# A change to a kernel

A Trainium2 kernel in raw Bass. Each change is traced through the code before it is run; then its result is given, and at the end why.

## The inputs

From the reference program:

~~~python
D_MODEL = 1024
BATCH = 1
SEQ = 2048
DEPTH = 1
HEAD_DIM = 64
ATTN_GROUPS = ((128, 1), (512, 4), (2048, 16))
N_ATTN_GROUPS = len(ATTN_GROUPS)
HEADS_PER_GROUP = 8
N_ATTN_HEADS = N_ATTN_GROUPS * HEADS_PER_GROUP
ATTN_OUT_WIDTH = HEADS_PER_GROUP * HEAD_DIM
QKV_WIDTH = 3 * N_ATTN_HEADS * HEAD_DIM
BLOCK = 128
REL_BUCKETS = 32
REL_MAX_DIST = 2048
SSM_WIDTH = D_MODEL // 2
SSM_GROUP = 16
SSM_GROUPS = SSM_WIDTH // SSM_GROUP
SSM_STATE = 64
IN_WIDTH = QKV_WIDTH + SSM_WIDTH + 2 * D_MODEL
N_EXPERTS = 32
TOP_K = 4
D_FF = D_MODEL
SWIGLU_LIMIT = 7.0
SWIGLU_ALPHA = 1.702
EPS = 1e-6
kernel_name = "hybrid_dilated_attn_s5_moe_block"
~~~

The reference program's inputs, by name, type and shape:

~~~text
x: float32 [1, 2048, 1024]
g_mix: float32 [1, 1024]
w_in: float32 [1, 1024, 7168]
q_gain: float32 [1, 3, 64]
k_gain: float32 [1, 3, 64]
rel_bias: float32 [32, 24]
ssm_a_re: float32 [1, 32, 64]
ssm_a_im: float32 [1, 32, 64]
ssm_log_dt: float32 [1, 32]
ssm_b_re: float32 [1, 32, 64, 16]
ssm_b_im: float32 [1, 32, 64, 16]
ssm_c_re: float32 [1, 32, 16, 64]
ssm_c_im: float32 [1, 32, 16, 64]
ssm_d: float32 [1, 512]
w_glu: float32 [1, 512, 512]
b_glu: float32 [1, 512]
w_attn_proj: float32 [1, 512, 1024]
w_ssm_proj: float32 [1, 512, 1024]
w_out: float32 [1, 1024, 1024]
g_ffn: float32 [1, 1024]
w_router: float32 [1, 1024, 32]
b_router: float32 [1, 32]
w_gate_up: float32 [1, 32, 1024, 2048]
b_gate_up: float32 [1, 32, 2048]
w_down: float32 [1, 32, 1024, 1024]
b_down: float32 [1, 32, 1024]
~~~

## The kernel

This version passes the check below. Parts that the changes do not touch are left out, as marked.

~~~python
import math
from contextlib import ExitStack
import numpy as np
import concourse.bass as bass
from concourse import mybir
ALU = mybir.AluOpType
ACT = mybir.ActivationFunctionType
AX = mybir.AxisListType
F32 = mybir.dt.float32
F32R = mybir.dt.float32r
I32 = mybir.dt.int32
U32 = mybir.dt.uint32
ds = bass.ds
P = 128
# ... lines 15 to 18 left out
DH = 64
GROUPS = ((128, 1), (512, 4), (2048, 16))
HG = 8
AW = HG * DH
NFT = AW // P
# ... lines 24 to 31 left out
RW = DH + 2
SW = 512
SG, SC, SN = 32, 16, 64
PAIRS = SG // 2
TS = 16
NC = S // TS
# ... lines 38 to 52 left out
class Tools:
    used = []
# ... lines 55 to 57 left out
    def sb(self, name, shape, dt=F32):
        return self.ctx.enter_context(self.nc.sbuf_tensor(f"{self.tag}_{name}", list(shape), dt))
    def ps(self, name, shape=(P, 512), dt=F32):
        return self.ctx.enter_context(self.nc.psum_tensor(f"{self.tag}_{name}", list(shape), dt))
# ... lines 62 to 67 left out
        Tools.used = Tools.used + self.taken
# ... lines 69 to 71 left out
        self.cleared, Tools.used = Tools.used, []
    def sems(self, names):
        return [self.sem(n) for n in names.split()]
# ... lines 75 to 86 left out
def make_constants(nc, ident, upper, ones):
    with ExitStack() as ctx:
        t_ = Tools(nc, ctx, "cst")
        filled, made = t_.sems("filled made")
        with nc.Block() as block:
            @block.gpsimd
            def _(pool):
                pool.memset(ident[:, :], 0.0).then_inc(filled, 1)
# ... lines 95 to 97 left out
                pool.affine_select(out=ident[:, :], in_=ident[:, :], compare_op=ALU.not_equal, fill=1.0, base=0,
# ... lines 99 to 102 left out
def project(nc, x, g_row, w_in, ident, ssm, rel_bias, onehot, prm, rho, s5_d, rows_d, rep_d, u_d, qkv_d, gate_d,
# ... lines 104 to 114 left out
    BP = 4
# ... lines 116 to 182 left out
]
# ... lines 184 to 208 left out
    with ExitStack() as ctx:
        t_ = Tools(nc, ctx, "prj")
# ... lines 211 to 224 left out
        hss, hms, hrms, hrstd = (t_.sb(n, [P, 2, HG]) for n in ("hss", "hms", "hrms", "hrstd"))
        pt = [t_.ps(f"t{h}") for h in range(2)]
        po = [t_.ps(f"p{n}") for n in range(6)]
# ... lines 228 to 231 left out
        u_lead, map_lead = t_.sems("u_lead map_lead")
        (g_in, ss_ready, ms_ready, rms_ready, rstd_ready, h_ready, turned, high_ready, low_ready, wh_ready, wl_ready,
         w_free, mm, act_done, dve_done, gated, q_done, summed, sq_ready, hss_ready, hms_ready, hrms_ready,
         hrstd_ready) = t_.sems(
            "g_in ss_ready ms_ready rms_ready rstd_ready h_ready turned high_ready low_ready wh_ready wl_ready "
            "w_free mm act_done dve_done gated q_done summed sq_ready hss_ready hms_ready hrms_ready hrstd_ready")
        (sum_in, sum_step, sum_ready, sum_out, comb_ready, comb_out, a12_out, blk_step, blk_sum, blk_high,
         blk_ready) = t_.sems("sum_in sum_step sum_ready sum_out comb_ready comb_out a12_out blk_step blk_sum blk_high blk_ready")
        tab_out = [t_.sem(f"tab_out{z}") for z in range(2)]
        zeroed, pads_out = t_.sems("zeroed pads_out")
        (prm_in, dt_ready, step, decay_known, rho_ready, tab_ready, hot_in, negated, rows_mm, rows_saved,
         rows_out, rep_out) = t_.sems("prm_in dt_ready step decay_known rho_ready tab_ready hot_in negated rows_mm rows_saved "
                             "rows_out rep_out")
        cpad_out = [t_.sem(f"cpad_out{z}") for z in range(2)]
        (c_in, step_p, blocks_ready, cpad_ready, inm_ready, in_turned, first_mm, inT_saved, first_saved, inT_out,
         first_out, step_f) = t_.sems("c_in step_p blocks_ready cpad_ready inm_ready in_turned first_mm inT_saved first_saved inT_out "
# ... lines 248 to 260 left out
        rel = xt[0][0:BUCKETS + 1, 0:NG * HG]
        hot = [t[0:BUCKETS + 1, at:at + STEPS_W] for t, at in ((xt[0], 128), (xt[1], 0), (xt[1], 512))]
        rows = [t[0:HG, at:at + STEPS_W] for t, at in ((xt[2], 0), (xt[2], 512), (gb, 0))]
# ... lines 264 to 281 left out
        def splits_at(g):
            x, j = divmod(g, NJ)
# ... lines 284 to 291 left out
        with nc.Block() as block:
            @block.gpsimd
            def _(pool):
# ... lines 295 to 303 left out
                def row_sums(n):
                    xl, xu, z = xt
                    lo, hi = slice(0, AW), slice(AW, D)
# ... lines 307 to 357 left out
            def _(sp):
                def load_slice(s):
                    x, kk = divmod(s, KH)
# ... lines 361 to 371 left out
                def load_x(n):
# ... lines 373 to 376 left out
                    else:
                        pair, upper = divmod(n - 2 * NJ, 2)
# ... lines 379 to 387 left out
                def store_rows_of(n):
                    xl, xu, z = xt
                    lo, hi = slice(0, AW), slice(AW, D)
# ... lines 391 to 394 left out
                def store_row_sums(n):
                    xl, xu, z = xt
                    lo, hi = slice(0, AW), slice(AW, D)
# ... lines 398 to 449 left out
                def store_rows():
                    sp.wait_ge(rows_saved, NG)
                    for g in range(NG):
                        sp.dma_start(rows_d[g * HG:(g + 1) * HG, :], rows[g]).then_inc(rows_out, 16)
# ... lines 454 to 528 left out
            def _(pe):
                def turn(b):
                    pe.wait_ge(h_ready, b + 1)
                    for h in range(2):
                        if b:
                            pe.wait_ge(low_ready, 2 * (b - 1) + h + 1)
                        for k in range(4):
                            last = pe.transpose(pt[h][:, k * P:(k + 1) * P],
                                                xt[b % XR][:, (4 * h + k) * P:(4 * h + k + 1) * P], ident[:, :])
                        last.then_inc(turned, 1)
                def turn_block(i):
# ... lines 540 to 542 left out
                    for k in range(4):
                        last = pe.transpose(pt[i % 2][:, k * P:(k + 1) * P], src[:, k * P:(k + 1) * P], ident[:, :])
                    last.then_inc(turned, 1)
                def pair(p):
# ... lines 547 to 550 left out
                    for k in range(KT):
                        for r in range(2):
                            n = 2 * k + r
                            last = pe.transpose(pt[0][:, n * P:(n + 1) * P], inm[z][:, r, k * P:(k + 1) * P], ident[:, :])
# ... lines 555 to 564 left out
                for g in range(NSTEP):
                    x, j = divmod(g, NJ)
# ... lines 567 to 579 left out
                    for kk in range(KH):
# ... lines 581 to 586 left out
                        if mats[q][0] == GATE:
                            cols = slice(j * P, (j + 1) * P)
                            pairs = ((w[:, cols], h[:, kk, :]), (w[:, cols], l[:, kk, :]), (wlow[:, cols], h[:, kk, :]))
                        else:
                            toks = slice(j * P, (j + 1) * P)
                            pairs = ((h[:, kk, toks], w), (h[:, kk, toks], wlow), (l[:, kk, toks], w))
                        for n, (lhs, rhs) in enumerate(pairs):
                            last = pe.matmul(bank(g)[:, :], lhs, rhs, start=(start and kk == 0 and n == 0),
                                             stop=(kk == KH - 1 and n == 2), skip_group_check=True)
# ... lines 596 to 603 left out
                    if g == at(BIAS, 8):
                        pe.wait_ge(negated, 1)
                        pe.wait_ge(low_ready, NB1)
                        for n in range(NG):
                            if n == 2:
                                pe.wait_ge(rows_saved, 1)
                            pe.matmul(pt[n % 2][0:HG, 0:STEPS_W], rel[:, n * HG:(n + 1) * HG], hot[n], start=True,
                                      stop=True).then_inc(rows_mm, 1)
            @block.scalar
            def _(act):
# ... lines 614 to 626 left out
                def high(i):
# ... lines 628 to 633 left out
                def split(s):
                    act.wait_ge(raw_in[s % RAW], 16 * (s // RAW) + 16)
                    if s >= RING:
                        x, kk = divmod(s - RING, KH)
# ... lines 638 to 642 left out
                def sum_high(n):
                    o, kks = SUMMED[n // 2][0], slice(n % 2 * 2, n % 2 * 2 + 2)
# ... lines 645 to 707 left out
                high(0)
                high(1)
# ... lines 710 to 713 left out
                high(2)
                high(3)
                left = list(range(len(outs)))
                for g in range(NSTEP + 4):
# ... lines 718 to 720 left out
                    if g in TILE_AT:
                        b = TILE_AT[g]
                        high(2 * b)
                        high(2 * b + 1)
# ... lines 725 to 734 left out
                    if g in block_at:
                        high(block_at[g])
# ... lines 737 to 750 left out
            def _(dve):
                tt, tsc, stt = dve.tensor_tensor, dve.tensor_scalar, dve.scalar_tensor_tensor
                def mean(b):
                    z = slice(b % 2, b % 2 + 1)
# ... lines 755 to 761 left out
                def normalise(b):
                    z = slice(b % 2, b % 2 + 1)
# ... lines 764 to 770 left out
                def low(i):
                    half, o, j = blocks_[i]
                    part = (slice(None), slice(None), slice(j * P, (j + 1) * P))
# ... lines 774 to 789 left out
                def head_means(g):
                    if g in out_of and out_of[g] in q_no:
                        i = q_no[out_of[g]]
                        dve.wait_ge(sq_ready, i + 1)
                        dve.tensor_reduce(hss[:, i % 2, :], sq[:, :].rearrange("p (h d) -> p h d", h=HG), AX.X,
                                          ALU.add).then_inc(hss_ready, 1)
                        dve.wait_ge(hss_ready, i + 1)
                        tsc(hms[:, i % 2, :], hss[:, i % 2, :], 1.0 / DH, EPS, ALU.mult, ALU.add).then_inc(hms_ready, 1)
                def head_scales(g):
                    if g in out_of and out_of[g] in q_no:
# ... lines 800 to 804 left out
                        heads = ot[e % OR][:, :].rearrange("p (h d) -> p h d", h=HG)
                        tt(heads, heads, hrstd[:, i % 2, :].unsqueeze(2).to_broadcast([P, HG, DH]),
                           ALU.mult).then_inc(q_done, 1)
                go_blk = Steps(dve, blk_step)
                def sum_op(n):
                    o, x, y, op = SUMMED[n // 8]
                    part, what = ((0, 0), (0, 1), (0, 2), (1, 0), (1, 1), (1, 2), (0, 3), (1, 3))[n % 8]
                    kks = slice(part * 2, part * 2 + 2)
# ... lines 813 to 829 left out
                go = Steps(dve, step)
# ... lines 831 to 847 left out
                def maps():
                    t4 = vv[8:12]
                    one, two = slice(0, PAIRS), slice(PAIRS, 2 * PAIRS)
# ... lines 851 to 939 left out
                def table(b):
                    ct, sn = tabs[b % 2]
                    q = slice(b * BP, (b + 1) * BP)
# ... lines 943 to 961 left out
                def bias_rows():
                    for g in range(NG):
                        dve.wait_ge(rows_mm, g + 1)
                        dve.tensor_copy(rows[g], pt[g % 2][0:HG, 0:STEPS_W]).then_inc(rows_saved, 1)
                def blocks(p):
                    for h in range(2):
                        rows, cols = slice(SN * h, SN * (h + 1)), slice(SC * h, SC * (h + 1))
                        dve.tensor_copy(bblk[p % 2][rows, 0, cols], br[rows, p, :]).then_inc(blocks_ready, 1)
                        tsc(bblk[p % 2][rows, 1, cols], bi[rows, p, :], -1.0, None, ALU.mult).then_inc(blocks_ready, 1)
                def save_pair(p):
# ... lines 972 to 978 left out
                    tt(skip, ident[0:2 * SC, 0:SC], ident[0:2 * SC, SC:2 * SC], ALU.add)
# ... lines 980 to 997 left out
                low(0)
                low(1)
# ... lines 1000 to 1003 left out
                low(2)
                low(3)
                making_maps, making_tables = maps(), tables()
                for g in range(NSTEP + 3):
# ... lines 1008 to 1010 left out
                    if g in TILE_AT:
                        b = TILE_AT[g]
                        low(2 * b)
                        low(2 * b + 1)
# ... lines 1015 to 1021 left out
                    if g in block_at:
                        low(block_at[g])
# ... lines 1024 to 1044 left out
def s5(nc, u_d, ident, rho, s5_d, y_out, loads, early, rows0):
    tab_d, cpad_d, inT_d, first_d = s5_d
    BP = 4
    NB = PAIRS // BP
# ... lines 1049 to 1051 left out
    with ExitStack() as ctx:
        t_ = Tools(nc, ctx, "s5")
# ... lines 1054 to 1069 left out
        ps_t = t_.ps("t", (P, 4, P))
        ps_x = [t_.ps(f"x{z}", (P, 2, 2, NC)) for z in range(2)]
        ps_y = [t_.ps(f"y{z}", (P, 2, W)) for z in range(2)]
        ps_o = [t_.ps(f"o{z}", (P, 4, NC)) for z in range(2)]
        next_in, half_ordered = t_.sems("next_in half_ordered")
        tok_in = [None] + [t_.sem(f"tok_in{f}") for f in range(1, NB)]
        tab_in, map_in, cpad_in, f_in, y_stored = ([t_.sem(f"{n}{z}") for z in range(2)] for n in (
            "tab_in", "map_in", "cpad_in", "f_in", "y_stored"))
        (ordered, zeroed, u_turned, u8_ready, x_mm, x_saved, step_v, rotated, scanned, st_ready, y_mm, y_saved, o_turned,
         o_saved) = t_.sems(
            "ordered zeroed u_turned u8_ready x_mm x_saved step_v rotated scanned st_ready y_mm y_saved o_turned "
            "o_saved")
        with nc.Block() as block:
            @block.sync
            def _(sp):
                tokens = u_d.rearrange("(p j) c -> p j c", j=TS)
                def load_tok(f):
                    cols = slice(f * P, (f + 1) * P)
                    sp.dma_start(tok[:, :, cols], tokens[:, :, cols]).then_inc(tok_in[f], 16)
                def load_maps(b):
                    q = slice(b * BP, (b + 1) * BP)
# ... lines 1091 to 1104 left out
                def load_outputs(b):
                    q = slice(b * BP, (b + 1) * BP)
# ... lines 1107 to 1114 left out
                def store(b):
                    sp.wait_ge(o_saved, 4 * (b + 1))
# ... lines 1117 to 1124 left out
                for b in range(2, NB):
                    load_maps(b)
                for b in range(2, NB):
# ... lines 1128 to 1133 left out
                for b in range(NB):
                    store(b)
                sp.wait_ge(next_in, 16 * len(loads))
                for z in range(2):
                    sp.wait_ge(y_stored[z], 16 * NB // 2)
            @block.gpsimd
            def _(pool):
# ... lines 1141 to 1154 left out
                for b in range(1, NB):
                    order(b)
            @block.tensor
            def _(pe):
                def turn_inputs(p):
                    b, q = divmod(p, BP)
# ... lines 1161 to 1166 left out
                    for h in range(2):
                        for k in range(KT):
                            steps = ust[b % 2][:, 2 * q + h, k * JT:(k + 1) * JT, :]
                            last = pe.transpose(ps_t[:, 2 * h + k, :], steps.rearrange("p j c -> p (j c)"), ident[:, :])
                    last.then_inc(u_turned, 1)
                def chunk_states(p):
                    b, q = divmod(p, BP)
# ... lines 1174 to 1183 left out
                    for r in range(2):
                        for h in range(2):
                            rows = slice(SN * h, SN * (h + 1))
# ... lines 1187 to 1219 left out
                def turn_outputs(b):
                    pe.wait_ge(y_saved, BP * b + BP)
                    for n in range(4):
                        i = 4 * b + n
                        if i >= 2:
                            pe.wait_ge(o_saved, i - 1)
                        for j in range(4):
                            last = pe.transpose(ps_o[i % 2][:, j, :], tok[:, 4 * n + j, b * P:(b + 1) * P], ident[:, :])
# ... lines 1228 to 1230 left out
                for b in range(NB):
# ... lines 1232 to 1234 left out
                    if b + 2 < NB:
                        forward(b + 2)
                turn_outputs(NB - 1)
            @block.scalar
            def _(act):
                def save_inputs(p):
                    b, q = divmod(p, BP)
# ... lines 1242 to 1265 left out
                for b in range(NB):
                    save_outputs(b)
                    if b + 2 < NB:
                        forward(b + 2)
            @block.vector
            def _(dve):
                tt, stt = dve.tensor_tensor, dve.scalar_tensor_tensor
                go = Steps(dve, step_v)
                def scan(b):
                    z = b % 2
                    ct, sn = tab[z][:, 0, :, :], tab[z][:, 1, :, :]
                    q = slice(b * BP, (b + 1) * BP)
# ... lines 1278 to 1288 left out
                    tt(z_in[:, 0, :, :], rt[0], rt[1], ALU.add)
                    go(tt(z_in[:, 1, :, :], rt[2], rt[3], ALU.subtract))
                    dve.tensor_tensor_scan(flat(z_out), flat(decay), flat(z_in), 0.0, ALU.mult, ALU.add).then_inc(scanned, 1)
                    dve.wait_ge(scanned, b + 1)
                    re, im = z_out[:, 0, :, :], z_out[:, 1, :, :]
                    for t, x, w in ((rt[0], re, ct), (rt[1], im, sn), (rt[2], im, ct)):
                        tt(t, x, w, ALU.mult)
                    go(tt(rt[3], re, sn, ALU.mult))
                    if b >= 2:
                        dve.wait_ge(y_mm, BP * (b - 1))
                    n = NC - 1
                    for h in range(2):
                        rows = slice(SN * h, SN * (h + 1))
                        tt(st[z][rows, h, 0, :, 1:], rt[0][rows, :, 0:n], rt[1][rows, :, 0:n], ALU.subtract)
                        last = stt(st[z][rows, h, 1, :, 1:], rt[2][rows, :, 0:n], -1.0, rt[3][rows, :, 0:n], ALU.mult,
                                   ALU.subtract)
                    go(last)
                    dve.sem_inc(st_ready, 1)
                def flat(t):
                    return t[:, :, :, :].rearrange("p r q n -> p (r q n)")
                def save_yT(b):
                    if b >= 2:
                        dve.wait_ge(y_stored[b % 2], 16 * (b // 2))
                    for n in range(4):
                        i = 4 * b + n
                        dve.wait_ge(o_turned, i + 1)
                        dve.tensor_copy(yT[b % 2][:, :].rearrange("p (n j) -> p j n", j=TS)[:, 4 * n:4 * n + 4, :],
                                        ps_o[i % 2][:, :, :]).then_inc(o_saved, 1)
                for b in range(2):
                    scan(b)
                for b in range(NB):
                    if b + 2 < NB:
                        scan(b + 2)
                    save_yT(b)
def bucket_onehot():
    hot = np.zeros((BUCKETS + 1, len(GROUPS), STEPS_W), np.float32)
    exact = BUCKETS // 2
    for g, (window, dilation) in enumerate(GROUPS):
        steps = 2 * P - 1 - np.arange(STEPS_W)
        inside = (steps >= 0) & (steps <= window // dilation)
        dist = np.clip(steps, 0, None) * dilation
        far = exact + (np.log(np.maximum(dist, 1).astype(np.float32) / exact) / np.log(MAX_DIST / exact)
                       * (BUCKETS - exact)).astype(np.int32)
        bucket = np.where(dist < exact, dist, np.minimum(far, BUCKETS - 1))
        hot[bucket[inside], g, np.nonzero(inside)[0]] = 1.0
        hot[BUCKETS, g] = np.where(inside, 0.0, MASKED)
    return hot
def shifted_bias(rep_d, g):
    return bass.AP(rep_d.tensor, rep_d.offset + g * HG * STEPS_W + P - 1,
                   [[len(GROUPS) * HG * STEPS_W - 1, P], [STEPS_W, HG], [1, 2 * P]])
def attention(nc, qkv_d, gains, rep_d, ident, pieces, spare, early, rows0, y_src, att_d):
    NB, PR = 6, 3
    AO = 4
    blocks = [(0, b * P, 1, b == 0) for b in range(NT)]
    blocks += [(1, b * 4 * P + r, 4, b == 0) for r in range(4) for b in range(NT // 4)]
    blocks += [(2, r, 16, True) for r in range(16)]
    NBL = len(blocks)
    PB = HG // 2
    NU = NBL * PB
    with ExitStack() as ctx:
        t_ = Tools(nc, ctx, "att")
        bias = [early[:, :].rearrange("p (h s) -> p h s", h=HG)]
        bias += [t_.sb(f"bias{g}", [P, HG, 2 * P]) for g in range(1, len(GROUPS))]
        blk = [rows0[:, :].rearrange("p (i n) -> p i n", i=3)]
        blk += [spare[:, r * 3 * AW:(r + 1) * 3 * AW].rearrange("p (i n) -> p i n", i=3) for r in range(NB - 1)]
        qz = [t_.sb(f"qz{z}", [P, HG, P]) for z in range(2)]
        kT = [t_.sb(f"kT{z}", [P, NFT, 2 * P]) for z in range(2)]
# ... lines 1356 to 1374 stand in the diff
            return n < NBL and not blocks[n][3]
        kept = [sum(goes_on(m + 1) for m in range(n)) for n in range(NBL + 1)]
        with nc.Block() as block:
            @block.sync
            def _(sp):
                def load(n):
                    g, row, step, _ = blocks[n]
                    if n >= NB:
                        sp.wait_ge(pv_mm, PB * (n - NB + 2))
                    sp.dma_start(blk[n % NB][:, :, :], qkv_d[g, row:row + (P - 1) * step + 1:step, :, :]).then_inc(
                        blk_in[n % NB], 16)
                def load_bias(g):
                    sp.dma_start(bias[g][:, :, :], shifted_bias(rep_d, g)).then_inc(bias_in[g], 16)
                for n in range(1, NB - 1):
                    load(n)
                for g in range(1, len(GROUPS)):
                    load_bias(g)
                for n in range(NBL):
                    if n + NB - 1 < NBL:
                        load(n + NB - 1)
                    if n % 2 == 0 and n // 2 < len(pieces):
                        r = n // 2
                        if r >= PR:
                            sp.wait_ge(low, r - PR + 1)
                        sp.dma_start(raw[r % PR][:, :], pieces[r][0]).then_inc(raw_in[r % PR], 16)
                    if n == NT + 1:
# ... lines 1401 to 1407 stand in the diff
                for z in range(AO):
                    sp.wait_ge(ao_out[z], 16 * len(range(z, NBL, AO)))
            @block.gpsimd
            def _(pool):
                for z in range(2):
                    pool.memset(qz[z][:, :, :], 0.0).then_inc(zeros, 1)
                t_.clear_used(pool)
                for n in range(NBL):
                    if goes_on(n + 1):
                        pool.wait_ge(k_ready, n + 1)
                        if n:
                            pool.wait_ge(s_mm, PB * n)
                        pool.tensor_copy(kT[(n + 1) % 2][:, :, 0:P], kT[n % 2][:, :, P:2 * P]).then_inc(k_kept, 1)
                    if n % 2 and n // 2 < len(pieces):
                        r = n // 2
                        _, h, l = pieces[r]
                        pool.wait_ge(raw_in[r % PR], 16 * (r // PR) + 16)
                        pool.tensor_copy(h, raw[r % PR][:, :]).then_inc(high, 1)
                        pool.wait_ge(high, r + 1)
                        pool.tensor_tensor(l, raw[r % PR][:, :], h.bitcast(F32), ALU.subtract).then_inc(low, 1)
            @block.tensor
            def _(pe):
                def turn_q(n):
                    if n:
                        pe.wait_ge(blk_in[n % NB], 16 * (n // NB) + (16 if n % NB else 0))
                        pe.wait_ge(k_ready, n)
                    for f in range(NFT):
                        last = pe.transpose(qk[:, f, :], blk[n % NB][:, 0, f * P:(f + 1) * P], ident[:, :])
                    last.then_inc(q_turned, 1)
                def turn_k(n):
                    pe.wait_ge(q_ready, 2 * n + 2)
                    for f in range(NFT):
                        last = pe.transpose(qk[:, f, :], blk[n % NB][:, 1, f * P:(f + 1) * P], ident[:, :])
                    last.then_inc(k_turned, 1)
                def scores(u):
                    n, j = divmod(u, PB)
                    off = first(n)
                    if j == 0:
# ... lines 1446 to 1455 stand in the diff
                    n = u // PB
                    pe.wait_ge(p_ready, 2 * u + 2)
                    if u >= 2:
                        pe.wait_ge(pt_ready, u - 1)
                    for e in range(2):
                        for k in range(first(n) // P, 2):
                            last = pe.transpose(tb[u % 2][:, e, k * P:(k + 1) * P], pp[u % 3][:, e, k * P:(k + 1) * P],
                                                ident[:, :])
                    last.then_inc(t_mm, 1)
                def values(u):
# ... lines 1466 to 1493 stand in the diff
                act.wait_ge(zeros, 2)
                def save_q(n):
                    act.wait_ge(q_turned, n + 1)
                    for e in range(2):
                        rows = slice(DH * e, DH * e + DH)
                        act.activation(qz[n % 2][rows, e:HG:2, :], qk[rows, :, :], ACT.Copy).then_inc(q_ready, 1)
                def probabilities(u):
                    n, j = divmod(u, PB)
                    off = first(n)
                    for e in range(2):
                        h = 2 * j + e
                        act.wait_ge(s_read, 2 * u + e + 1)
                        if e == 0 and u >= 3:
# ... lines 1507 to 1525 stand in the diff
                                         ALU.mult).then_inc(gain_ready, 1)
                dve.wait_ge(gain_ready, 1)
                def save_k(n):
                    g = blocks[n][0]
                    dve.wait_ge(k_turned, n + 1)
                    dve.tensor_scalar(kT[n % 2][:, :, P:2 * P], qk[:, :, :], gains[1][:, g:g + 1], None,
                                      ALU.mult).then_inc(k_ready, 1)
                def add_bias(u):
                    n, j = divmod(u, PB)
                    off = first(n)
                    if j == 0 and n and blocks[n][0] != blocks[n - 1][0]:
                        dve.wait_ge(bias_in[blocks[n][0]], 16)
                    if j == 0 and n >= AO:
                        dve.wait_ge(ao_out[n % AO], 16 * (n // AO))
                    dve.wait_ge(s_mm, u + 1)
                    if u >= 3:
# ... lines 1542 to 1548 stand in the diff
                    off = first(u // PB)
                    dve.wait_ge(t_mm, u + 1)
# ... lines 1551 to 1564 stand in the diff
    NO = D // P
    NG = len(GROUPS)
    COMBINE_AT, TURN_AT, SPLIT_AT = ((2, 3, 4, 5), (0, 1, 3, 4)), ((3, 4, 5, 6), (1, 3, 4, 5)), (1, 0)
    GLU_AT = {2: (0, 1), 4: (2, 3)}
    GATED_AT, LOAD_AT = (3, 5), ((2, 3, 4, 5), (1, 2, 4, 5))
    GR, MR, OB = 3, 3, 4
    with ExitStack() as ctx:
        t_ = Tools(nc, ctx, "mix")
        ring = [t_.sb(f"ring{r}", [P, 2, CH]) for r in range(GR)]
        gh, gl, wsh, wsl, wah, wal = weights
        a_at, c_at, m_at = KA * CH, KA * CH + 2 * NG * HG * RW, KA * CH + 2 * NG * HG * RW + 2 * AW
        y = early[:, :].rearrange("p (k n) -> p k n", k=KA)
        yh, yl, ah, al = ([t_.sb(f"{n}{z}", [P, KA, CH], F32R) for z in range(2)] for n in ("yh", "yl", "ah", "al"))
        sg = [spare[:, z * CH:(z + 1) * CH] for z in range(2)]
        mx = [rows0[:, r * CH:(r + 1) * CH] for r in range(MR)]
        tb = [t_.sb(f"tb{z}", [P, CH]) for z in range(2)]
        bg = t_.sb("bg", [P, KA])
        a = [[spare[:, a_at + n * HG * RW:a_at + (n + 1) * HG * RW].rearrange("p (h w) -> p h w", h=HG)
              for n in range(z * NG, (z + 1) * NG)] for z in range(2)]
        low, den, rden = ([spare[:, at + z * HG:at + (z + 1) * HG] for z in range(2)]
                          for at in (2 * CH + 2 * HG * n for n in range(3)))
        dif, wgt, part = ([spare[:, at + z * NG * HG:at + (z + 1) * NG * HG].rearrange("p (g h) -> p g h", g=NG)
                           for z in range(2)] for at in (2 * CH + 6 * HG + 2 * NG * HG * n for n in range(3)))
        comb, (m1, m2) = ([spare[:, at + n * AW:at + (n + 1) * AW] for n in range(2)] for at in (c_at, m_at))
        pg = [t_.ps(f"g{z}") for z in range(2)]
        pt = [t_.ps(f"t{z}", (P, NFT, P)) for z in range(2)]
        po = [t_.ps(f"o{z}") for z in range(OB)]
        ring_in = [t_.sem(f"ring_in{r}") for r in range(GR)]
        a_in = [t_.sem(f"a_in{z}") for z in range(2)]
        mx_out = [t_.sem(f"mx_out{r}") for r in range(MR)]
        (bg_in, y_in, yh_ready, yl_ready, glu_mm, sig, gated, y2h_ready, y2l_ready, step, added,
         dif_ready, w_ready, combined, turned, ah_ready, al_ready, mm, weighed_a, weighed_b, mx_ready, wo_in) = t_.sems(
            "bg_in y_in yh_ready yl_ready glu_mm sig gated y2h_ready y2l_ready step added "
            "dif_ready w_ready combined turned ah_ready al_ready mm weighed_a weighed_b mx_ready wo_in")
        with nc.Block() as block:
            @block.sync
            def _(sp):
                def load_gates(t):
                    c, o = divmod(t, NO)
                    r = t % GR
                    if t >= GR:
                        sp.wait_ge(weighed_a, t - GR + 1)
                        sp.wait_ge(weighed_b, t - GR + 1)
                    sp.dma_start(ring[r][:, :, :], gate_d[:, o:2 * NO:NO, c * CH:(c + 1) * CH]).then_inc(ring_in[r], 16)
                def load_y(c):
                    sp.wait_ge(y2l_ready, KA * c)
                    sp.dma_start(y[:, :, :], yT_d[:, :, c * CH:(c + 1) * CH]).then_inc(y_in, 16)
                def load_att(n):
                    if n >= 2:
                        sp.wait_ge(combined, n - 1)
                    for g in range(NG):
                        sp.dma_start(a[n % 2][g][:, :, :].rearrange("p h w -> p (h w)"),
                                     att_d[g, n * P:(n + 1) * P, :]).then_inc(a_in[n % 2], 16)
                def store(t):
                    c, o = divmod(t, NO)
                    sp.wait_ge(mx_ready, t + 1)
                    sp.dma_start(mixed_d[:, o, c * CH:(c + 1) * CH], mx[t % MR][:, :]).then_inc(mx_out[t % MR], 16)
                load_att(0)
                load_att(1)
                sp.dma_start(bg[:, :], b_glu).then_inc(bg_in, 16)
                for t in range(GR):
                    load_gates(t)
                load_att(2)
                load_att(3)
                load_y(1)
                load_att(4)
                load_att(5)
# ... lines 1632 to 1658 left out
            def _(pe):
                def turn(n):
# ... lines 1661 to 1663 left out
                    for f in range(NFT):
                        last = pe.transpose(pt[n % 2][:, f, :], comb[n % 2][:, f * P:(f + 1) * P], ident[:, :])
# ... lines 1666 to 1782 left out
            def _(dve):
# ... lines 1784 to 1796 left out
                chain = Steps(dve, step)
                def compare(n):
                    z = n % 2
                    dve.wait_ge(a_in[z], 16 * NG * (n // 2) + 16 * NG)
                    m = [x[:, :, DH] for x in a[z]]
                    chain(tt(low[z][:, :], m[0], m[1], ALU.min))
                    chain(tt(low[z][:, :], low[z][:, :], m[2], ALU.min))
                    for g in range(NG):
                        last = tt(dif[z][:, g, :], low[z][:, :], m[g], ALU.subtract)
                    last.then_inc(dif_ready, 1)
                def combine(n):
                    z = n % 2
                    dve.wait_ge(w_ready, n + 1)
                    for g in range(NG):
                        last = tt(part[z][:, g, :], wgt[z][:, g, :], a[z][g][:, :, DH + 1], ALU.mult)
# ... lines 1812 to 1815 left out
                    chain(tt(part[z][:, :, :], wgt[z][:, :, :], rden[z][:, :].unsqueeze(1).to_broadcast([P, NG, HG]),
                             ALU.mult))
                    def weighted(dst, g):
                        return tt(dst[:, :].rearrange("p (h d) -> p h d", h=HG), a[z][g][:, :, 0:DH],
                                  part[z][:, g, :].unsqueeze(2).to_broadcast([P, HG, DH]), ALU.mult)
# ... lines 1821 to 1828 left out
                def save(n):
                    part_ = (slice(None), slice(None), slice(n % NBLK * P, (n % NBLK + 1) * P))
# ... lines 1831 to 1892 left out
def route(nc, x, mixed_d, w, early, g_row, w_router, b_router, ident, upper, ones, acc_d, h2_d, slots_d,
          table_d):
    with ExitStack() as ctx:
        t_ = Tools(nc, ctx, "rt")
# ... lines 1897 to 1918 left out
        both, upto, before, above = (t_.sb(n, [P, NK, NE]) for n in ("both", "upto", "before", "above"))
# ... lines 1920 to 1924 left out
        po = [[t_.ps(f"o{z}{h}") for h in range(2)] for z in range(2)]
        pt = [t_.ps(f"t{h}") for h in range(2)]
        pl, pr = t_.ps("l"), t_.ps("r")
# ... lines 1928 to 1931 left out
        (wh_ready, wl_ready, mh_ready, ml_ready, c_in, iot, mm, x1_ready, step, ms_ready, rms_ready, h2_ready, turned, h2T_ready, lg_mm, ex_in,
         ex_ready, mask_ready, rank_mm, rank_read, pay_ready, pay_free, sc_out, cnt_mm, fin, tab_out) = t_.sems(
            "wh_ready wl_ready mh_ready ml_ready c_in iot mm x1_ready step ms_ready rms_ready h2_ready turned h2T_ready lg_mm ex_in "
            "ex_ready mask_ready rank_mm rank_read pay_ready pay_free sc_out cnt_mm fin tab_out")
        rows = lambda ap, t: ap[ds(t * P, P), :]
        with nc.Block() as block:
# ... lines 1938 to 2009 left out
            def _(pe):
# ... lines 2011 to 2025 left out
                def turn(t, z):
                    pe.wait_ge(h2_ready, t + 3)
                    for h in range(2):
                        if h == 0:
                            pe.wait_ge(h2T_ready, 2 * t + 2)
                        for k in range(4):
                            last = pe.transpose(pt[h][:, k * P:(k + 1) * P],
                                                h2[z][:, (4 * h + k) * P:(4 * h + k + 1) * P], ident[:, :])
# ... lines 2034 to 2092 left out
            def _(dve):
# ... lines 2094 to 2148 left out
                def tile(i, z, more):
                    t = 2 * i + z
                    chain = Steps(dve, step, FRONT + PER * t)
# ... lines 2152 to 2161 left out
                normalise(0, 0, 0, Steps(dve, step), True)
# ... lines 2163 to 2169 left out
                choose(NT - 1, 1, Steps(dve, step, FRONT + PER * (NT - 1)))
                chain = Steps(dve, step, PER * NT)
# ... lines 2172 to 2222 left out
def experts(nc, ident, w_gu, b_gu, w_down, b_down, h2_d, acc_d, slots_d, table_d):
# ... lines 2224 to 2226 left out
    with ExitStack() as ctx:
        t_ = Tools(nc, ctx, "ex")
# ... lines 2229 to 2248 left out
        down = [t_.ps(f"d{n}") for n in range(B6)]
        gu = [t_.ps(f"g{j}") for j in range(2)]
        wg_in = [t_.sem(f"wg_in{r}") for r in range(RAW)]
        wd_in = [t_.sem(f"wd_in{r}") for r in range(RAW)]
        (tab_in, sl0_in, b_in, bd_in, wgh_ready, wgl_ready, wdh_ready, wdl_ready, gu_mm, down_mm, gu_read, act_ready, gate_read, sig,
         part_ready, lower, prod, at_step, turned, xh_ready, xl_ready, sl_in, g_in, cur_ready, b_ready, y_ready, y_scaled, y_out,
         y_free, pos_ready, lim_in, inside_ready, rows_in, rows_high, rows_split, own_ready, chosen_ready) = t_.sems(
# ... lines 2256 to 2281 left out
        with nc.Block() as block:
# ... lines 2283 to 2398 left out
            def _(pe):
                pe.sem_inc(down_mm, 1)
                ends = numbers(pe)
                def turn(i, b, nb, size=LARGE):
                    g, h = divmod(b, 2)
                    if b >= 2 and size is not None and not four_banks(size):
                        pe.wait_ge(xl_ready, B6 * i + b - 1)
                    for k in range(4):
                        last = pe.transpose(turn_bank(b, size)[:, k * P:(k + 1) * P],
                                            xg[:, g, (4 * h + k) * P:(4 * h + k + 1) * P], ident[:, :])
# ... lines 2409 to 2432 left out
                def add_row(out, m, cols):
                    pe.matmul(out[0:m, :], chosen[:, 0:m], biases_[:, cols], start=False, stop=False)
                def down_product(i, f, g, ng, size):
# ... lines 2436 to 2443 left out
                    for h in range(2):
                        out, cols = down[2 * g + h], slice(h * 512, (h + 1) * 512)
                        if stacked(g, size):
                            for m, w in ((P, wdh), (P // 2, wdl)) if f == 0 else ((P // 2, wdl), (P, wdh)):
                                if f == NF - 1 and m == P and picked(size):
                                    add_row(out, P // 2, cols)
                                last = pe.matmul(out[0:m, :], ath[z][:, g * P:g * P + m], w[z][:, cols],
                                                 start=(f == 0 and m == P), stop=(f == NF - 1 and m == P))
                            continue
                        for a, w in ((ath, wdh), (ath, wdl), (atl, wdh)):
                            if f == NF - 1 and a is atl and picked(size):
                                add_row(out, P, cols)
                            last = pe.matmul(out[:, :], a[z][:, g * P:(g + 1) * P], w[z][:, cols],
# ... lines 2457 to 2489 left out
            def _(act):
# ... lines 2491 to 2504 left out
                def save_x(i, nb, size=LARGE):
                    for b in range(nb):
                        g, h = divmod(b, 2)
# ... lines 2508 to 2516 left out
                def weigh(i, size):
# ... lines 2518 to 2520 left out
                    for b in (2, 3, 0, 1):
                        g, h = divmod(b, 2)
# ... lines 2523 to 2529 left out
                def tile(i, size):
# ... lines 2531 to 2539 left out
                    for f in range(NF):
# ... lines 2541 to 2551 left out
                        di, nf = divmod(f + 2, NF)
                        split_gate_up(i + di, nf, 2 * NF * i + 2 * f + 2)
                        di, nf = divmod(f + 1, NF)
# ... lines 2555 to 2570 left out
            def _(dve):
# ... lines 2572 to 2576 left out
                tsc(biases_[2 * NE:, :], ident[2 * NE:, 0:1].to_broadcast([P - 2 * NE, D]), 0.0, None,
# ... lines 2578 to 2590 left out
                def save_x(i, nb, size=LARGE):
                    for b in range(nb):
                        g, h = divmod(b, 2)
                        part = (slice(None), slice(4 * h, 4 * h + 4), slice(g * P, (g + 1) * P))
# ... lines 2595 to 2597 left out
                def tile(i, size):
                    nb = 2 * -(-size // P)
                    w, tail = slice(0, size), (nb // 2 - 1) * P
# ... lines 2601 to 2645 left out
                def add_lower(i, nb, size):
                    for b in range(nb - 2, nb):
                        g, h = divmod(b, 2)
                        cols = slice(h * 512, (h + 1) * 512)
                        dve.wait_ge(lower, 2 * i + h + 1)
                        stt(y[0:P // 2, g, cols], down[b][P // 2:P, :], cur[0:P // 2, g, 1:2].bitcast(F32),
                            y[0:P // 2, g, cols], ALU.mult, ALU.add).then_inc(y_ready, counts_for(b, nb))
                def add_bias(i, nb, size):
# ... lines 2654 to 2656 left out
                    for b in range(nb):
                        g, h = divmod(b, 2)
                        cols = slice(h * 512, (h + 1) * 512)
                        if stacked(g, size):
                            tt(y[0:P // 2, g, cols], down[b][0:P // 2, :], bd[0:P // 2, cols], ALU.add).then_inc(lower, 1)
                        else:
                            tt(y[:, g, cols], down[b][:, :], bd[:, cols], ALU.add).then_inc(y_ready, counts_for(b, nb))
                    if stacked(nb // 2 - 1, size):
                        for b in range(nb - 2, nb):
                            g, h = divmod(b, 2)
                            cols = slice(h * 512, (h + 1) * 512)
                            dve.wait_ge(lower, 2 * i + h + 1)
                            tt(y[0:P // 2, g, cols], down[b][P // 2:P, :], y[0:P // 2, g, cols],
# ... lines 2670 to 2679 left out
def hybrid_layer(nc, a, acc_d):
    Tools.used = []
# ... lines 2682 to 2685 left out
    att_d = scratch("att_d", [len(GROUPS), S, HG * RW])
    yT_d = scratch("yT_d", [P, SW // P, S])
    mixed_d = scratch("mixed_d", [P, KD, S])
    rows_d = scratch("rows_d", [len(GROUPS) * HG, STEPS_W])
    rep_d = scratch("rep_d", [P, len(GROUPS) * HG * STEPS_W])
# ... lines 2691 to 2697 left out
    with ExitStack() as outer:
        keep = Tools(nc, outer, "k")
        ident, upper, ones = (keep.sb(n, [P, P]) for n in ("ident", "upper", "ones"))
        make_constants(nc, ident, upper, ones)
        with ExitStack() as over:
# ... lines 2703 to 2706 left out
            project(nc, a["x"], a["g_mix"], a["w_in"], ident,
# ... lines 2708 to 2712 left out
            loads = [(rows0[:, :].rearrange("p (i n) -> p i n", i=3), qkv_d[0, 0:P, :, :]),
                     (early[:, :].rearrange("p (h s) -> p h s", h=HG), shifted_bias(rep_d, 0))]
            loads += [(dst[DH * h:DH * (h + 1), :], src) for h in range(2)
                      for dst, src in zip(gains, (a["q_gain"], a["k_gain"]))]
            s5(nc, u_d, ident, rho, s5_d, yT_d, loads, early, rows0)
            spare = Tools(nc, over, "wo").sb("spare", [P, KD * D])
            with ExitStack() as ctx:
# ... lines 2720 to 2727 left out
                attention(nc, qkv_d, gains, rep_d, ident, pieces, spare, early, rows0, yT_d[:, :, 0:CH], att_d)
                mix(nc, ident, yT_d, att_d, gate_d, weights, a["b_glu"], a["w_out"], spare, early, rows0,
                    a["x"][0:P, :], mixed_d)
            route(nc, a["x"], mixed_d, spare[:, :].rearrange("p (k n) -> p k n", k=KD), early, a["g_ffn"], a["w_router"], a["b_router"], ident,
                  upper, ones, acc_d, h2_d, slots_d, table_d)
        experts(nc, ident, a["w_gu"], a["b_gu"], a["w_down"], a["b_down"], h2_d, acc_d, slots_d, table_d)
# ... lines 2734 to 2742 left out
def kernel(x, g_mix, w_in, q_gain, k_gain, rel_bias, ssm_a_re, ssm_a_im, ssm_log_dt, ssm_b_re, ssm_b_im, ssm_c_re,
# ... lines 2744 to 2748 left out
    slots = np.zeros((SLOTS, 2), np.int32)
# ... lines 2750 to 2776 left out
~~~

## The check

Each version is built for the chip and then run in the instruction-level simulator with its race detector on. The run must end, and the outputs must be finite and agree with the reference within bounds. A version can fail by a data race, a semaphore race, a deadlock, NaN or inf, wrong values, a read of memory that it has not written, or a refusal by the build. The simulator fills memory that was never written with NaN and refuses most reads of bytes that still belong to an earlier tile.

## Change 1, to the kernel above

~~~diff
--- before.py
+++ after.py
@@ -1356,19 +1356,20 @@
         sc = [t_.sb(f"sc{z}", [P, 2, 2 * P]) for z in range(3)]
         pp = [t_.sb(f"pp{z}", [P, 2, 2 * P]) for z in range(3)]
         ppT = [t_.sb(f"ppT{z}", [P, 2, 2 * P]) for z in range(3)]
+        oT = [t_.sb(f"oT{z}", [P, P]) for z in range(2)]
         ao = [t_.sb(f"ao{z}", [P, HG, RW]) for z in range(AO)]
         raw = [t_.sb(f"raw{r}", [P, 2 * AW]) for r in range(PR)]
-        sb = [t_.ps(f"s{z}", (P, 2, 2 * P)) for z in range(3)]
+        sb = [t_.ps(f"s{z}", (P, 2, 2 * P)) for z in range(2)]
         tb = [t_.ps(f"t{z}", (P, 2, 2 * P)) for z in range(2)]
-        ob = [t_.ps(f"o{z}") for z in range(2)]
+        ob, obT = t_.ps("o", (P, P)), [t_.ps(f"oT{z}", (P, P)) for z in range(2)]
         qk = t_.ps("qk", (P, NFT, P))
         blk_in = [t_.sem(f"blk_in{r}") for r in range(NB)]
         ao_out = [t_.sem(f"ao_out{z}") for z in range(AO)]
         raw_in = [t_.sem(f"raw_in{r}") for r in range(PR)]
         bias_in = [t_.sem(f"bias_in{g}") for g in range(len(GROUPS))]
         (y0_in, gain_ready, high, low, zeros, q_turned, q_ready, k_turned, k_ready, k_kept, s_mm, s_read, p_ready, t_mm, pt_ready, pv_mm,
-         o_saved) = t_.sems("y0_in gain_ready high low zeros q_turned q_ready k_turned k_ready k_kept s_mm s_read p_ready t_mm "
-                            "pt_ready pv_mm o_saved")
+         ot_ready, o_mm, o_saved) = t_.sems("y0_in gain_ready high low zeros q_turned q_ready k_turned k_ready k_kept s_mm s_read p_ready t_mm "
+                            "pt_ready pv_mm ot_ready o_mm o_saved")
         def first(n):
             return P if blocks[n][3] else 0
         def goes_on(n):
@@ -1401,7 +1402,7 @@
                         sp.wait_ge(s_read, 2 * PB * NT)
                         sp.dma_start(early[:, :].rearrange("p (k n) -> p k n", n=CH), y_src).then_inc(y0_in, 16)
                     g, row, step, _ = blocks[n]
-                    sp.wait_ge(o_saved, n + 1)
+                    sp.wait_ge(o_saved, PB * (n + 1))
                     sp.dma_start(att_d[g, row:row + (P - 1) * step + 1:step, :],
                                  ao[n % AO][:, :, :].rearrange("p h w -> p (h w)")).then_inc(ao_out[n % AO], 16)
                 sp.wait_ge(y0_in, 16)
@@ -1446,10 +1447,10 @@
                         pe.wait_ge(k_ready, n + 1)
                         if not off:
                             pe.wait_ge(k_kept, kept[n])
-                    if u >= 3:
-                        pe.wait_ge(s_read, 2 * (u - 3) + 2)
+                    if u >= 2:
+                        pe.wait_ge(s_read, 2 * (u - 2) + 2)
                     for e in range(2):
-                        last = pe.matmul(sb[u % 3][:, e, off:], qz[n % 2][:, 2 * j + e, :], kT[n % 2][:, j, off:],
+                        last = pe.matmul(sb[u % 2][:, e, off:], qz[n % 2][:, 2 * j + e, :], kT[n % 2][:, j, off:],
                                          start=True, stop=True)
                     last.then_inc(s_mm, 1)
                 def turn_p(u):
@@ -1466,28 +1467,36 @@
                     n, j = divmod(u, PB)
                     k0 = first(n) // P
                     pe.wait_ge(pt_ready, u + 1)
-                    if j == 0 and n >= 2:
-                        pe.wait_ge(o_saved, n - 1)
-                    for e in range(2):
-                        cols = slice((2 * j + e) * DH, (2 * j + e + 1) * DH)
-                        for k in range(k0, 2):
-                            last = pe.matmul(ob[n % 2][:, cols], ppT[u % 3][:, e, k * P:(k + 1) * P],
-                                             blk[(n - 1 + k) % NB][:, 2, cols], start=(k == k0), stop=(k == 1))
+                    if u >= 2:
+                        pe.wait_ge(ot_ready, u - 1)
+                    for k in range(k0, 2):
+                        for e in range(2):
+                            cols = slice((2 * j + e) * DH, (2 * j + e + 1) * DH)
+                            last = pe.matmul(obT[u % 2][DH * e:DH * (e + 1), :], blk[(n - 1 + k) % NB][:, 2, cols],
+                                             ppT[u % 3][:, e, k * P:(k + 1) * P], start=(k == k0), stop=(k == 1),
+                                             skip_group_check=True)
                     last.then_inc(pv_mm, 1)
+                def turn_o(u):
+                    pe.wait_ge(ot_ready, u + 1)
+                    if u:
+                        pe.wait_ge(o_saved, u)
+                    pe.transpose(ob[:, :], oT[u % 2][:, :], ident[:, :]).then_inc(o_mm, 1)
                 turn_q(0)
                 turn_k(0)
-                for step in range(NU + 3):
+                for step in range(NU + 5):
                     n, j = divmod(step, PB)
                     if step < NU:
                         scores(step)
-                    if n + 1 < NBL:
+                    if step < NU and n + 1 < NBL:
                         if j == 0:
                             turn_q(n + 1)
                         elif j == 2:
                             turn_k(n + 1)
                     if 0 <= step - 2 < NU:
                         turn_p(step - 2)
-                    if 0 <= step - 3:
+                    if 0 <= step - 5:
+                        turn_o(step - 5)
+                    if 0 <= step - 3 < NU:
                         values(step - 3)
             @block.scalar
             def _(act):
@@ -1507,19 +1516,20 @@
                             act.wait_ge(t_mm, u - 2)
                         act.activation(pp[u % 3][:, e, off:], sc[u % 3][:, e, off:], ACT.Exp, bias=ao[n % AO][:, h, DH:DH + 1],
                                        scale=-1.0, accum_out=ao[n % AO][:, h, DH + 1:DH + 2]).then_inc(p_ready, 1)
-                def save_o(n):
-                    act.wait_ge(pv_mm, PB * (n + 1))
-                    act.activation(ao[n % AO][:, :, 0:DH], ob[n % 2][:, :].rearrange("p (h d) -> p h d", h=HG),
+                def save_o(u):
+                    n, j = divmod(u, PB)
+                    act.wait_ge(o_mm, u + 1)
+                    act.activation(ao[n % AO][:, 2 * j:2 * j + 2, 0:DH], ob[:, :].rearrange("p (h d) -> p h d", h=2),
                                    ACT.Copy).then_inc(o_saved, 1)
                 save_q(0)
-                for u in range(NU):
+                for u in range(NU + 4):
                     n, j = divmod(u, PB)
-                    probabilities(u)
-                    if j == 0 and n + 1 < NBL:
-                        save_q(n + 1)
-                    if j == 3 and n:
-                        save_o(n - 1)
-                save_o(NBL - 1)
+                    if u < NU:
+                        probabilities(u)
+                        if j == 0 and n + 1 < NBL:
+                            save_q(n + 1)
+                    if u >= 4:
+                        save_o(u - 4)
             @block.vector
             def _(dve):
                 dve.scalar_tensor_tensor(gains[1][:, :], gains[0][:, :], -(DH ** -0.5), gains[1][:, :], ALU.mult,
@@ -1542,7 +1552,7 @@
                         dve.wait_ge(p_ready, 2 * (u - 3) + 2)
                     for e in range(2):
                         h = 2 * j + e
-                        dve.tensor_tensor_reduce(sc[u % 3][:, e, off:], sb[u % 3][:, e, off:],
+                        dve.tensor_tensor_reduce(sc[u % 3][:, e, off:], sb[u % 2][:, e, off:],
                                                  bias[blocks[n][0]][:, h, off:], 1.0, MASKED, ALU.add, ALU.min,
                                                  ao[n % AO][:, h, DH:DH + 1]).then_inc(s_read, 1)
                 def save_p(u):
@@ -1551,14 +1561,21 @@
                     if u >= 3:
                         dve.wait_ge(pv_mm, u - 2)
                     dve.tensor_copy(ppT[u % 3][:, :, off:], tb[u % 2][:, :, off:]).then_inc(pt_ready, 1)
+                def save_ot(u):
+                    dve.wait_ge(pv_mm, u + 1)
+                    if u >= 2:
+                        dve.wait_ge(o_mm, u - 1)
+                    dve.tensor_copy(oT[u % 2][:, :], obT[u % 2][:, :]).then_inc(ot_ready, 1)
                 save_k(0)
-                for step in range(NU + 2):
+                for step in range(NU + 4):
                     n, j = divmod(step, PB)
                     if step < NU:
                         add_bias(step)
-                    if j == 2 and n + 1 < NBL:
+                    if step < NU and j == 2 and n + 1 < NBL:
                         save_k(n + 1)
-                    if step >= 2:
+                    if step >= 4:
+                        save_ot(step - 4)
+                    if 2 <= step < NU + 2:
                         save_p(step - 2)
 def mix(nc, ident, yT_d, att_d, gate_d, weights, b_glu, w_out, spare, early, rows0, x_rows, mixed_d):
     KA = AW // P
~~~

### Trace

1. Hunks in order.
   - Allocation: adds SBUF `oT0/oT1` [128,128]. `sb` goes from 3 to 2 tensors. `ob` becomes one [128,128], and `obT` is two [128,128]. Adds semaphores `ot_ready` and `o_mm`.
   - SP: the store waits `o_saved` at `PB * (n + 1)`.
   - `scores`: `sb[u % 2]`, with the wait moved to `u - 2`.
   - `values`: operands swapped, output `obT[u % 2][DH*e:DH*(e+1)]`, k outside e, wait on `ot_ready`. New `turn_o`. The PE loop runs to NU+5.
   - ACT: `save_o` per pair, loop to NU+4.
   - DVE: reads `sb[u % 2]`; new `save_ot`; loop to NU+4.

2. PSUM space. Before: s 3, t 2, o 2, qk 1, each 2 KiB, giving 8 banks. After: s 2, t 2, o 1, oT 2, qk 1. At one bank per tensor that is 8 again, so it fits. Could the three 512-byte tensors share a bank and collide, for instance PE writing `obT[1]` while DVE reads `obT[0]`? That depends on the allocator's rounding, and no printed line shows it. The total is exactly 8 only when each takes a bank. Nothing printed establishes a fault; this stays a residual risk.

3. SBUF space. `oT` adds 1 KiB per partition. Attention's own tensors:
   - bias 16, qz 8, kT 8, sc/pp/ppT 18, ao 8.25, raw 12 KiB: 70.25, now 71.25 KiB.
   - `mix` stands in the same scope with the same weights, spare, early and rows0. `early` holds 4·CH = 2048 words, so CH = 512. It allocates ring 12, eight `yh..al` 64 and tb 4 KiB, about 80 KiB.

   Attention stays below what `mix` already needs. Space closes.

4. Arithmetic of `values`. The stationary operand is `blk[...][:, 2, cols]`, [128 keys, 64]. The moving operand is `ppT[u % 3][:, e, k*P:(k+1)*P]`, [128 keys, 128 queries]. The output is [64 d, 128 queries] at partition 0 or 64, which is the transpose of the old output. After both e, `obT` rows are (e, d). `turn_o` turns them to [query, (e d)]. `save_o` splits with h=2, d=64 into `ao[..., 2*j:2*j + 2, 0:DH]`, heads 2j and 2j+1. This matches the old `cols`.

5. Written-bits. With k0 = 0 the order is (k0,e0) start, (k0,e1) start, (k1,e0) add, (k1,e1) add. Does e1's start clear e0's bits? e0 covers partitions 0-63, quadrants 0 and 1; e1 covers 64-127, quadrants 2 and 3. The Trainium skill's PSUM page states that the clear covers the bank times the quadrants written, and that groups in different quadrants are independent. e0's bits survive, so its k=1 product adds. With k0 = 1 each group is one start-and-stop matmul. No other matmul comes between them in the PE stream. `skip_group_check=True` covers the interleaved groups. Operands are SBUF fp32 and output is PSUM, legal for TensorE.

6. `obT` reuse. `values(u)` waits `ot_ready >= u-1`, meaning `save_ot(0..u-2)` have completed. For u=2 that is 1, so `save_ot(0)` has read `obT[0]`. For u=101, 100 increments cover `save_ot(99)`. `save_ot(u)` waits `pv_mm >= u+1`, attached to the last matmul. The TensorE page says matmuls complete in program order, so e0's results have landed too.

7. `oT` and `ob` reuse. `save_ot(u)` waits `o_mm >= u-1`: u=2 needs `turn_o(0)`, the last reader of `oT[0]`. `turn_o(u)` waits `ot_ready >= u+1` for its source and `o_saved >= u` for `ob`: u=1 needs `save_o(0)`. `save_o(u)` waits `o_mm >= u+1`. Each write of single `ob` follows its previous read. Each semaphore has one incrementing engine.

8. `sb` with two buffers. `scores(2)` waits `s_read >= 2`, both reads of `sb[0]` by `add_bias(0)`. `scores(100)` waits 198, both reads of pair 98. `add_bias(u)` reads `sb[u % 2]` after `s_mm >= u+1`. Writer and reader index alike. `sc` keeps its three slots and its `p_ready` wait.

9. `ppT` and `blk`. `save_p(u)` waits `pv_mm >= u-2`, so `values(u-3)` is done with `ppT[u % 3]`. `load(n)` waits `PB*(n-NB+2)`; for n=6 that is 8, so blocks 0 and 1, the readers of `blk[0]`, are finished. `pv_mm` still increments once per pair, so these counts hold.

10. `ao` and the store. `o_saved` now rises PB=4 per block. SP waits 4 for block 0 and 4·NBL for the last; the total is NU = 4·NBL. Is the accumulator column `DH+1` finished? `save_o` follows `o_mm`, `ot_ready`, `pv_mm`, `pt_ready`, `t_mm` and finally `p_ready` of that pair, so it is ordered. Rewriting `ao` for block n≥4 follows DVE's `ao_out` wait; ACT inherits it through `s_read` in `probabilities` before it reaches that block's `save_o`.

11. Deadlock at a middle step s.
   - PE s: `scores(s)` needs DVE s-2; `turn_p(s-2)` needs ACT s-2 and `save_p(s-4)` at DVE s-2; `turn_o(s-5)` needs `save_ot(s-5)` at DVE s-1 and `save_o(s-6)` at ACT s-2; `values(s-3)` needs `save_p(s-3)` and `save_ot(s-5)`, both DVE s-1.
   - DVE s: `add_bias(s)` needs PE s; `save_ot(s-4)` needs `values(s-4)` and `turn_o(s-6)`, both PE s-1; `save_p(s-2)` needs PE s.
   - ACT s: `probabilities(s)` needs DVE s; `save_o(s-4)` needs `turn_o(s-4)`, which is PE s+1.

   Does the last one close a cycle? PE s+1 needs only DVE up to s and ACT up to s-1 for the pair chain. At a j=0 step `scores` needs `save_q` from the previous block's first step, and `save_k` from its third. At j=2 `turn_k` needs `save_q` of ACT step s-2, issued before that step's `save_o`. All are earlier. No cycle.

12. First and last trips. At PE step 3 `values(0)` runs; at step 5 `turn_o(0)` runs, then `values(2)`. DVE step 4 runs `save_ot(0)`, which feeds both. ACT u=4 runs `save_o(0)`. At the end: `values(NU-1)` at PE step NU+2, `save_ot(NU-1)` at DVE step NU+3, `turn_o(NU-1)` at PE step NU+4 (the last of `range(NU + 5)`), `save_o(NU-1)` at u=NU+3. The `< NU` guards stop `scores`, `values` and `save_p` overruns.

13. SP against the deeper pipeline. Store n needs ACT step 4n+7. The next load, n+6, is first used at PE step 4(n+5) = 4n+20. `add_bias` of block n+4 at DVE step 4n+16 needs that store. Both leave slack.

14. Weighing. No unordered access, short count or cycle was found. The riskiest new access is the interleaved start in `obT`, closed by `obT[u % 2][DH * e:DH * (e + 1), :]` splitting at a quadrant boundary. Next is single `ob`, closed by `pe.wait_ge(o_saved, u)`. The residual doubt is how sub-bank PSUM tensors are placed. The forecast is a pass.

Verdict before the run: it passes the check (chance of passing: 86 in 100).

### Result

The version was refused by the build.

~~~text
ValueError: Tensor name 'att_oT0' already used (TensorDebugInfo(tensor_name='att_oT0', format='NC', shape=VecI64([128, 128])))
  line 2791, in kernel: hybrid_layer(nc, a, out)
  line 2745, in hybrid_layer: attention(nc, qkv_d, gains, rep_d, ident, pieces, spare, early, rows0, yT_d[:, :, 0:CH], att_d)
  line 1364, in attention: ob, obT = t_.ps("o", (P, P)), [t_.ps(f"oT{z}", (P, P)) for z in range(2)]
  line 61, in ps: return self.ctx.enter_context(self.nc.psum_tensor(f"{self.tag}_{name}", list(shape), dt))
~~~

## Trying a fix

The build refuses a second tensor called 'att_oT0'. Both `sb` and `ps` in `Tools` register `f"{self.tag}_{name}"`, and attention's tag is "att". The added SBUF line `oT = [t_.sb(f"oT{z}", [P, P]) for z in range(2)]` takes att_oT0 and att_oT1 first. Line 1364 then asks `t_.ps(f"oT{z}", (P, P))` for att_oT0 again, through `psum_tensor` at line 61; z=1 would repeat the clash on att_oT1. A separate memory space does not separate the names, and the two Python variables do not either. A repair must give each tensor a distinct name. Renaming the PSUM pair after its variable `obT` suffices; renaming the SBUF pair would serve equally. No other tensor name printed in `attention` repeats.

~~~diff
--- before.py
+++ after.py
@@ -1362,5 +1362,5 @@
         sb = [t_.ps(f"s{z}", (P, 2, 2 * P)) for z in range(2)]
         tb = [t_.ps(f"t{z}", (P, 2, 2 * P)) for z in range(2)]
-        ob, obT = t_.ps("o", (P, P)), [t_.ps(f"oT{z}", (P, P)) for z in range(2)]
+        ob, obT = t_.ps("o", (P, P)), [t_.ps(f"obT{z}", (P, P)) for z in range(2)]
         qk = t_.ps("qk", (P, NFT, P))
         blk_in = [t_.sem(f"blk_in{r}") for r in range(NB)]
~~~

The PSUM pair becomes att_obT0 and att_obT1, which no printed tensor in attention uses, so this refusal should go. Shapes, counts and waits are untouched. The build stopped before any later line was tested, so a hidden fault remains possible: how three 512-byte PSUM tensors are placed in banks, and the interleaved starts at partitions 0 and 64. The waits of `ot_ready`, `o_mm` and `o_saved` close on recounting. A pass is likely. Chance of passing: 82 in 100.

The patched version passed the check.

The run confirms that the distinct PSUM names end this refusal, and the check found no second fault behind it; the patched version was not run on a chip. The patch cures the fault for the check, adds no order and gives up nothing: the swapped product, `turn_o` and all waits stay. The forecast's doubts about bank placement and the interleaved starts brought no failure in the check. No other printed place needs mending.

## Why change 1 failed

The deciding rule is that SBUF and PSUM tensors share one set of names. It comes from the message; that the strings are equal comes from the code. Before the change no name met another: the PSUM outputs were `f"o{z}"`, while SBUF held names such as `f"ao{z}"` and `f"ppT{z}"`. The change brought the same stem into both spaces.

On a chip. The build refuses this version, so no program exists and nothing reaches a chip.

The trace in hindsight. Step 1 listed "SBUF `oT0/oT1`" but gave the PSUM tensors only by the Python variable, "`obT` is two [128,128]", so the equal strings did not stand side by side there. Steps 2 and 3 then examined the two allocations only for banks and bytes. No step expanded the `name` arguments through `sb` and `ps`, both printed. That the builder rejects a repeat is stated by the message; the duplicate itself was visible and needed to be raised as a question.

Step 14 called sub-bank PSUM placement the residual doubt and forecast a pass; the doubt lay in the wrong property of that line. The patched version keeps these shapes, so its result agrees with step 2's finding that the tensors fit. It does not show how they are placed in banks. Steps 5 to 8, on the interleaved starts and the reuse of `obT`, `oT`, `ob` and `sb`, hold by the printed lines, and the patched version keeps those lines. Step 13's "ACT step 4n+7" agrees with `save_o(u - 4)` for the last pair 4n+3 of block n.

To carry over. When a change adds on-chip tensors through naming helpers, expand every new name to its full string, prefix included, and compare it with the other names across SBUF and PSUM together, since this builder refused a repeat between the two.
